# A change to a kernel

A Trainium2 kernel in raw Bass. Each change is traced through the code before it is run; then its result is given, and at the end why.

## The inputs

From the reference program:

~~~python
D_MODEL = 1024
BATCH = 1
SEQ = 512
DEPTH = 1
CHUNK = 64
Q_BLOCK = 128
CONV_DIM = D_MODEL // 2
CONV_WIDTH = 3
N_HEADS = 8
NOPE_DIM = 64
ROPE_DIM = 32
V_DIM = 64
Q_LORA = 384
KV_LORA = 256
ROPE_THETA = 10000.0
D_FF = 2816
PLE_DIM = 256
EPS = 1e-6
QK_DIM = NOPE_DIM + ROPE_DIM
SPLIT_SIZES = (CONV_DIM, CONV_DIM, CONV_DIM, Q_LORA, KV_LORA, ROPE_DIM, D_MODEL, D_MODEL)
N_IN = CONV_DIM * 3 + Q_LORA + KV_LORA + ROPE_DIM + 2 * D_MODEL
DEPTH_2 = 2
N_A_LAYERS = DEPTH_2 // 2
N_B_LAYERS = DEPTH_2 - N_A_LAYERS
MEM_LEN = 256
MEM_HEADS = 4
MEM_HEAD_DIM = 64
MEM_W = MEM_HEADS * MEM_HEAD_DIM
MIX_W = D_MODEL
MAIN_W = MIX_W - MEM_W
GLA_HEADS = 4
GLA_DV = MAIN_W // GLA_HEADS
GLA_DK = GLA_DV // 2
GLA_RANK = 16
GLA_GATE_NORM = 16.0
GLA_CHUNK = 16
NSA_HEADS = 12
NSA_GROUPS = 4
NSA_HEAD_DIM = MAIN_W // NSA_HEADS
NSA_REP = NSA_HEADS // NSA_GROUPS
CMP_BLOCK = 32
CMP_STRIDE = 16
CMP_HIDDEN = 128
SEL_BLOCK = 64
SEL_TOPK = 16
WINDOW = 512
Q_BLOCK_2 = 64
def setup_inputs(seed=0):
    out = dict(first_inputs(seed))
    for name, value in second_inputs(seed + 1).items():
        if name != "x":
            out[name + "_2"] = value
    return out
def setup_inputs(seed=0):
    import zlib
    import numpy as np
    out = dict(_drawn_inputs(seed))
    spreads = {}
    factors = {'g_q_lat': 8.0,
     'g_kv_lat': 7.558,
     'b_ffn_conv': 7.341,
     'mem_2': 2.972,
     'norm_mix_2': 8.0,
     'norm_mem_2': 8.0,
     'w_mem_kv_2': 2.954,
     'norm_ffn_2': 8.0,
     'conv_b_2': 8.0,
     'gla_w_gate_up_2': 4.158,
     'gla_b_gate_2': 37.217,
     'gla_out_norm_2': 8.0,
     'kv_norm_2': 24.841,
     'cmp_pos_2': 32.265,
     'cmp_b1_2': 176.815,
     'cmp_b2_2': 200.0,
     'rel_bias_2': 12.988,
     'final_norm_2': 22.89}
    for name, (base, spread) in spreads.items():
        noise = np.random.default_rng([zlib.crc32(name.encode()), seed]).standard_normal(out[name].shape)
        drawn = base * np.exp(spread * noise) if base else spread * noise
        out[name] = jnp.asarray(drawn.astype(out[name].dtype))
    for name, factor in factors.items():
        out[name] = (out[name] * factor).astype(out[name].dtype)
    return out
~~~

## The kernel

This version passes the check below. Parts that the changes do not touch are left out, as marked.

~~~python
from contextlib import ExitStack
import numpy as np
import concourse.bass as bass
from concourse import mybir
P = 128
S = 512
TT = S // P
D = 1024
KD = D // P
EPS = 1e-6
NEG = -1e30
CONV = 512
KC_ = CONV // P
Q_LORA, KV_LORA = 384, 256
HA, NOPE, ROPE, VD = 8, 64, 32, 64
QK = NOPE + ROPE
# ... lines 17 to 21 left out
MEM = 256
MH, MDH = 4, 64
GH, GDK, GDV, GR = 4, 96, 192, 16
QUAD = 32
NH, NG, NDH = 12, 4, 64
# ... lines 27 to 31 left out
RING = 4
RAW = 2
UNIT = 1024
LEVELS = 7
SW = (1 + 2 + 3 + 4) * P
LAG = 2
# ... lines 38 to 51 left out
NSA_ORDER = [(REP * (2 * t + g) + r) for t in range(NG // 2) for r in range(REP) for g in range(2)]
def _pack(blocks):
    units, at = [], UNIT
# ... lines 55 to 61 left out
def _cols(w, first, n=P):
# ... lines 63 to 71 left out
def weight_units(a):
# ... lines 73 to 93 left out
    at = 3 * CONV
# ... lines 95 to 98 left out
    turned = np.concatenate([r[:, h:], r[:, :h]], 1)
# ... lines 100 to 127 left out
    for first in range(2 * nk, 2 * nk + 2 * nv, 256):
# ... lines 129 to 137 left out
    heads = [w[:, NDH * x:NDH * (x + 1)] for x in NSA_ORDER]
    heads = np.concatenate(heads, 1)
# ... lines 140 to 152 left out
    at, where = 0, {}
# ... lines 154 to 162 left out
COL, N_COL = _column_layout()
# ... lines 164 to 170 left out
        at = COL[name] + shift
# ... lines 172 to 194 left out
        at = COL[f"pos{i}"]
        out[:, at:at + LP] = a["cmp_pos_2"][i].reshape(LP, P).T
        at = COL[f"w2_{i}"]
# ... lines 198 to 269 left out
class Count:
    def __init__(self, eng):
        self.eng, self.n, self.loop = eng, {}, None
    def did(self, ins, sem, wait=True):
        ins.then_inc(sem, 1)
        self.n[sem] = self.n.get(sem, 0) + 1
        if wait:
            self.eng.wait_ge(sem, self.at(sem))
# ... lines 278 to 288 left out
    def leave(self, turns):
        _, start, per = self.loop
        for sem, n in self.n.items():
            made = n - start.get(sem, 0)
            assert made == per.get(sem, 0), (sem.name, made)
            self.n[sem] = start.get(sem, 0) + turns * made
        self.loop = None
def build_program(nc, weights, x_t, p_t, mem_t, cols, rws, positions, rel, wgate, consts, chunk, buckets,
# ... lines 297 to 332 left out
    def put(name, shape, at, dt=F32):
# ... lines 334 to 343 left out
    yhi = put("yhi", [P, KC_, S], 62 * KB, F32R)
    ylo = put("ylo", [P, KC_, S], 70 * KB, F32R)
# ... lines 346 to 356 left out
    s_a = put("s_a", [P, 4, SW], 32 * KB)
    pt_a = put("pt_a", [P, 2, SW], 52 * KB)
# ... lines 359 to 402 left out
    s_2 = put("s_2", [P, 4, SW], 54 * KB)
    pt_2 = put("pt_2", [P, 2, SW], 74 * KB)
# ... lines 405 to 413 left out
    sc = ctx.enter_context(nc.psum_tensor("sc", [P, 2, S], F32))
    pp = ctx.enter_context(nc.psum_tensor("pp", [P, 2, S], F32))
    ptp, pv = pp[:, 0, :], pp[:, 1, :]
    pvs = [ptp[:, :], pv[:, :]]
    ebank = [sc[:, 0, :], sc[:, 1, :], ptp[:, :], pv[:, :]]
    epair = [sc, pp]
# ... lines 420 to 422 left out
    conv, fprod = [sc[:, 0, :], sc[:, 1, :]], ptp[:, :]
    distances = nc.dram_tensor("distances", [NH, P * TW], F32, kind="Internal").ap()
    ident, ones = const[:, 0:P], const[:, P:2 * P]
# ... lines 426 to 429 left out
    names = ("rot_ready rot_placed apart_ready in_first_x in_first_w in_next_w in_soon in_wn in_wn2 wn_ready lr_raw w_open w_first w_split out_ready out_done w_used w_hi acc_free x_ready acc_ready ss_added rs_ready rt_ready rq_ready rs_taken "
             "o_free bc_ready sc_ready pn_ready act_copied dve_copied t_ready pv_done r_ready sc_clear kc_ready qn_ready cs_scored cp_ready cr_ready cn_ready ct_ready pc_ready mq_ready zw_ready in_w1 mm_ready x_free prod_ready tap_ready y_ready yh_ready mix_ready mh_ready in_rel in_bk in_const "
             "qkv_ready lr_ready in_wg in_sums la_ready e_ready g_ready kout_ready st_ready og_ready "
# ... lines 433 to 436 left out
             "dm_ready la_raw lah_ready ml_ready me_ready mn_ready mt_ready mc_ready gn_ready o_ready keys_done mv_ready mo_hi mo_ready zeroed ya_ready ya_taken fin_ready fin_roots fin_done").split()
    sem = {n: ctx.enter_context(nc.semaphore(n)) for n in names}
# ... lines 439 to 441 left out
    zeros = rstd_m[:, :]
    def causal(heads, dest, **more):
        offs = [sum(range(i + 1)) * P for i in range(TT)]
# ... lines 445 to 451 stand in the diff
            heads = [(lambda i, hd=hd: qf[0:QK, hd, i * P:(i + 1) * P], lambda w, hd=hd: kf[0:QK, hd, w], chunkm,
                      lambda b, hd=hd: va[:, b, hd * VD:(hd + 1) * VD]) for hd in (2 * pair, 2 * pair + 1)]
            yield causal(heads, (yhi, ylo, pair))
    def memory_couples(mq, layer):
        for pair in range(MH // 2):
            items, turns = [], []
            for e in range(2):
                p, hd = slice(e * MDH, (e + 1) * MDH), 2 * pair + e
                items.append([dict(q=[mq[p, pair, i * P:(i + 1) * P]], k=mkt[layer][p, pair, :], n=MEM,
                                   bias=zeros, off=MEM * i) for i in range(TT)])
                turns.append([[dict(v=mv[layer][:, b, hd * MDH:(hd + 1) * MDH],
                                    src=[MEM * i + b * P for i in range(TT)])] for b in range(MEM // P)])
            yield dict(items=items, turns=turns, dest=(xhi, xlo, 6 + pair), opens=True, closes=True, gate=None,
                       compressed=None)
    def branch_couples():
        def half(e):
            return slice(e * NDH, (e + 1) * NDH)
        for pair in range(NH // 2):
            t = pair // REP
            for b in range(2):
                heads = [(lambda i, e=e: qn[half(e), pair, i * P:(i + 1) * P],
                          lambda keys, e=e: kn[b][half(e), t, keys], toep[:, 2 * pair + e, :],
                          lambda kb, e=e: vn[b][:, kb, (2 * t + e) * NDH:(2 * t + e + 1) * NDH]) for e in range(2)]
                yield causal(heads, (xhi, xlo, pair), opens=b == 0, closes=b == 1,
                             gate=lambda i, e, b=b, pair=pair: gt[:, i, NH * (b + 1) + 2 * pair + e:NH * (b + 1) + 2 * pair + e + 1],
                             compressed=pair if b else None)
    class Plan:
        def __init__(self, couples, before):
            n = dict(before.n) if before else dict(item=0, turn=0, act=0, dve=0, pv=0, pair=0, couple=0)
            self.first = dict(n)
            self.couples, before, latest, held = list(couples), None, None, [None, None]
            for c in self.couples:
                rounds = len(c["items"][0])
                assert rounds == TT
                c.update(item=n["item"], turn=n["turn"], pv=n["pv"], pair=n["pair"], copy={}, before=before)
                before = c
# ... lines 488 to 495 stand in the diff
                c["held"], held[c["slot"]] = held[c["slot"]], c
                c["latest"], latest = latest, c
                n["couple"] += 1
                n["pv"] += len(c["turns"][0])
# ... lines 500 to 502 left out
            self.shift = (tiles - self.first["item"]) % 4
        def bank(self, item):
            return (item + self.shift) % 4
# ... lines 506 to 519 stand in the diff
            return 0
        return max([before["pv"] + j + 1 for j in range(len(before["turns"][0]))
                    if place(before, j)[0] < a1 and a0 < place(before, j)[1]], default=0)
    def turned_of(c, j, e):
        before, x = c["held"], c["items"][e][j]
        if before is None:
            return 0
        return max([before["turn"] + 2 * k + e + 1 for k, parts in enumerate(before["turns"][e]) for y in parts
                    if any(a < x["off"] + x["n"] and x["off"] < a + P for a in y["src"])], default=0)
    plan_a = Plan(latent_couples(), None)
    branches = list(branch_couples())
    plan_2 = Plan(branches[:2] + list(memory_couples(mq2, 1)) + branches[2:], plan_a)
    block = ctx.enter_context(nc.Block(no_gpsimd_drain=False))
    @block.sync
    def _(sp):
# ... lines 535 to 559 left out
    def _(pool):
        def split(unit, j, turn, used):
            pool.wait_ge(loaded[j], turn)
            if used is not None:
# ... lines 564 to 608 left out
        def normalise(plan, s):
            for c, j in [(c, j) for c in plan.couples for j in range(TT)]:
                pool.wait_ge(sem["r_ready"], (c["item"] + 2 * j) // 2 + 1)
                for e in range(2):
                    x = c["items"][e][j]
                    p_ = s[:, 2 * c["slot"] + e, x["off"]:x["off"] + x["n"]]
                    r = stat[:, c["slot"], 2, 2 * j + e:2 * j + e + 1]
# ... lines 616 to 624 left out
        normalise(plan_a, s_a)
# ... lines 626 to 639 left out
        for pair in range(2):
# ... lines 641 to 659 left out
    def _(pe):
# ... lines 661 to 666 left out
        def bank(tile, n=S, p=P):
# ... lines 668 to 676 left out
        def open_tile(tile, turn=None):
# ... lines 678 to 689 left out
        def spread(x_hi, x_lo, arrivals=None, between=None, order=range(KD), begun=(), apart=0, early=None):
# ... lines 691 to 693 left out
            for turn, k in enumerate(order):
# ... lines 695 to 698 left out
                for m in range(WIDE):
# ... lines 700 to 708 left out
                    slot, c = un % RING, piece % 8 * P
# ... lines 710 to 714 left out
        def stationary(x_hi, x_lo, kts, tiles, n=S, fresh=0, late=None, between=None, release=False):
            nonlocal t, un
            piece = 0
            for m in range(tiles):
                open_tile(t)
                for k in range(kts):
                    if piece % 8 == 0:
                        pe.wait_ge(sem["w_split"], un + 1)
                    if m == 0 and k < fresh and (late is None or k == 0 or k > late):
                        pe.wait_ge(sem["x_ready"], xs + (k if late is None else max(k, late)) + 1)
                    if between and (m, k) in between:
                        between[m, k]()
                    slot, c = un % RING, piece % 8 * P
# ... lines 728 to 744 left out
        def led(x_hi, x_lo, kts, tiles):
            nonlocal t, un
            order = [(m, k) for k in range(kts) for m in range(WIDE)] + [(m, k) for m in range(WIDE, tiles) for k in range(kts)]
            for piece, (m, k) in enumerate(order):
# ... lines 749 to 754 left out
                slot, c = un % RING, piece % 8 * P
# ... lines 756 to 759 left out
        def stationary_loop(x_hi, x_lo, turns, groups=4, kts=KD, fresh=None):
# ... lines 761 to 763 left out
            with pe.Fori(0, turns) as i:
                for m in range(groups):
                    open_tile(t + m, i * groups + (t + m - 3))
                    for k in range(kts):
# ... lines 768 to 772 left out
                        slot, c = (un + unit) % RING, k % 8 * P
# ... lines 774 to 778 left out
        def moving(x_hi, x_lo, kts, n, tiles=TT, release=False):
            nonlocal t, un
            per = UNIT // n
            for k in range(kts):
                if k % per == 0:
                    pe.wait_ge(sem["w_split"], un + 1)
                slot, c = un % RING, k % per * n
# ... lines 786 to 803 left out
        def half_moving(half):
# ... lines 805 to 807 left out
            for k in range(KD):
                if k % 4 == 0:
                    pe.wait_ge(sem["w_split"], un + k // 4 + 1)
                slot, c = (un + k // 4) % RING, k % 4 * 256
                for i in range(2):
                    a = slice((2 * half + i) * P, (2 * half + i + 1) * P)
                    three(bank(t + i, 256), xhi[:, k, a], xlo[:, k, a], whi[:, slot, c:c + 256],
                          wlo[:, slot, c:c + 256], k == 0, k == KD - 1, half and k % 4 == 0 and i == 0,
# ... lines 816 to 818 left out
        def sum_features(n, tiles=TT, last=None, meanwhile=None):
# ... lines 820 to 826 left out
            if pairs_done:
                pe.wait_ge(sem["o_free"], pairs_done)
            for i in range(tiles):
                m = nc.tensor.matmul(pv[:, i:i + 1], sqsum[:, i * P:(i + 1) * P], ones[:, 0:1],
                                     start=last is None or i == 0, stop=last is None, skip_group_check=True)
            if meanwhile is not None:
                meanwhile()
            if last is not None:
# ... lines 835 to 840 left out
        def spread_roots(of, tiles=TT, o=pv, done="rs_ready"):
            pe.wait_ge(sem["rq_ready"], bc)
            for i in range(tiles):
                m = nc.tensor.transpose(o[:, i * P:(i + 1) * P], of[:, i:i + 1].to_broadcast([P, P]), ident)
            m.then_inc(sem[done], 1)
        def memory(layer, sums, roots):
            nonlocal t, un, xs
            _, m_hi, m_lo = mem[layer]
            mark["mem", layer] = t
            for k in range(KD):
# ... lines 851 to 857 left out
                slot, c = un % RING, k % 2 * (UNIT // 2)
                first, last = k == 0, k == KD - 1
                done = sem["acc_ready"] if last else None
                for i in range(2):
# ... lines 862 to 864 left out
                    three(bank(t + i, MEM), whi[:, slot, w], wlo[:, slot, w], m_hi[:, k, :], m_lo[:, k, :],
                          first, last, k % 2 == 0 and i == 0, done)
                w = slice(c + 2 * P, c + UNIT // 2)
                for i in range(2):
# ... lines 869 to 871 left out
                    three(bank(t + 2 + i, MH * MDH), m_hi[:, k, a], m_lo[:, k, a], whi[:, slot, w],
                          wlo[:, slot, w], first, last, done=done)
# ... lines 874 to 888 left out
        def compressed_turn(j):
# ... lines 890 to 892 left out
            for i in range(TT):
                part = slice(i * P, (i + 1) * P)
                m = nc.tensor.transpose(sc[:, j % 2, part], s_c[:, j, part], ident)
            m.then_inc(sem["ct_ready"], 1)
        def query_part(k):
            nonlocal un
            if k == 0:
                pe.wait_ge(sem["w_split"], un + 1)
                pe.wait_ge(sem["rs_taken"], bc)
                pe.wait_ge(sem["o_free"], pairs_done)
            slot, w = un % RING, slice(k * P, (k + 1) * P)
            three(pv[:, :], whi[:, slot, w], wlo[:, slot, w], xhi[:, k, :], xlo[:, k, :], k == 0, k == KD - 1, k == 0,
                  sem["mq_ready"] if k == KD - 1 else None)
            un += k == KD - 1
        def branch_part(k):
            if k == 0:
                pe.wait_ge(sem["rs_taken"], bc)
# ... lines 910 to 916 stand in the diff
            pe.wait_ge(sem["rs_taken"], bc)
            opened = t
            plan.opened(opened)
            def scores(n, j):
                c, g = plan.couple(n), n * TT + j
                if between and g in between:
                    between[g]()
                for e in range(2):
                    item = c["item"] + 2 * j + e
                    if item - plan.first["item"] < 4:
                        pe.wait_ge(sem["acc_free"], opened - (opened - 1 - plan.bank(item)) % 4)
                    else:
                        pe.wait_ge(sem["s_ready"], item - 3)
                for e in range(2):
                    x = c["items"][e][j]
                    nc.tensor.matmul(acc[:, plan.bank(c["item"] + 2 * j + e), 0:x["n"]], x["q"][0], x["k"], start=True,
                                     stop=True).then_inc(sem["sc_ready"], 1)
# ... lines 934 to 951 stand in the diff
                last = k == len(c["turns"][0]) - 1
                for e in range(2):
                    who, count = c["copy"][k, e]
                    pe.wait_ge(sem[who + "_copied"], count)
                if c["opens"] and k == 0 and pairs_done >= 2:
                    pe.wait_ge(sem["o_free"], pairs_done - 1)
                o, (c0, _) = pvs[pairs_done % 2], place(c, k)
                if last and c["compressed"] is not None:
                    pair = c["compressed"]
                    pe.wait_ge(sem["pc_ready"], pair // 2 + 1)
                    nc.tensor.matmul(o, vcw[:, pair, :], pt_c[pair // 2], start=False, stop=False, skip_group_check=True)
                for part in range(len(c["turns"][0][k])):
                    size = P * len(c["turns"][0][k][part]["src"])
                    for e in range(2):
                        m = nc.tensor.matmul(o[e * 64:e * 64 + 64, S - size:S], c["turns"][e][k][part]["v"],
                                             pts[:, e, c0:c0 + size], start=c["opens"] and k == 0,
                                             stop=c["closes"] and last, skip_group_check=True)
                    c0 += size
# ... lines 970 to 998 stand in the diff
        def feed_forward(squared):
            nonlocal xs
            squares, roots = lambda: sum_features(KD), lambda: spread_roots(root_t)
            spread(xhi, xlo, between={4: squares, 7: roots} if squared else None)
            xs += KD
            stationary(xhi, xlo, KD, 1, between=None if squared else {(0, 2): squares, (0, 4): roots})
# ... lines 1005 to 1018 left out
        stationary(xhi, xlo, KD, 1, between={(0, 2): lambda: sum_features(KD), (0, 4): lambda: spread_roots(root_t)})
# ... lines 1020 to 1028 left out
        stationary(xhi, xlo, KD, 2, between={(0, 2): lambda: sum_features(3), (0, 6): lambda: spread_roots(root_t),
                                             (1, 2): lambda: sum_features(2), (1, 6): lambda: spread_roots(root_t)})
        stationary_loop(xhi, xlo, 3)
        xs += KC_
# ... lines 1033 to 1037 left out
        moving(lathi[:, 3:5, :], latlo[:, 3:5, :], 2, HA * VD)
        mark["k"] = t
        stationary(lathi[:, 3:5, :], latlo[:, 3:5, :], 2, 4)
        stationary(yhi, ylo, KC_, KD - 1)
# ... lines 1042 to 1049 stand in the diff
        stationary(xhi, xlo, KD, KD, fresh=KD, between={(3, 0): lambda: sum_features(KD, MEM // P),
                                                        (3, 3): lambda: spread_roots(rstd_mt, MEM // P)})
        xs += KD
        memory(0, 2, 3)
# ... lines 1054 to 1057 left out
        stationary(p_hi, p_lo, 2, KD, between={(3, 0): lambda: sum_features(KD), (4, 0): lambda: spread_roots(root_t)})
# ... lines 1059 to 1065 left out
        def low_rank():
            pe.wait_ge(sem["wn_ready"], 1)
            narrow(sc[:, 0, :], wn, QUAD, sem["lr_raw"])
            spread_roots(rstd_t)
        stationary(xhi, xlo, KD, 1, between={(0, 2): lambda: sum_features(KD), (0, 4): low_rank})
# ... lines 1071 to 1099 left out
        def memory_turns(pair):
            for b in range(2):
                for e in range(2):
# ... lines 1103 to 1105 left out
                    for i in range(TT):
                        m = nc.tensor.transpose(ebank[2 * b + e][:, i * P:(i + 1) * P],
                                                s_m[pair][:, e, i, b * P:(b + 1) * P], ident)
# ... lines 1109 to 1146 left out
        def products(turn):
            nonlocal t
            part, hd = G_ROUNDS[turn]
            for j in range(2 if part < 4 else 0):
# ... lines 1151 to 1153 left out
                for i in range(TT):
                    if lv == 0:
                        m = nc.tensor.transpose(acc[:, t % 4, i * GDK:(i + 1) * GDK], fb[:, i * P:(i + 1) * P],
                                                ident[0:GDK, 0:GDK])
# ... lines 1158 to 1180 left out
        for pair in range(2):
# ... lines 1182 to 1195 left out
        for turn in range(len(G_ROUNDS)):
# ... lines 1197 to 1204 left out
        def gla_out(i):
            if i == 0:
                pe.wait_ge(sem["g_ready"], e_done - 2)
            elif i == 1:
# ... lines 1209 to 1224 left out
        def og_turn(i):
            nonlocal t
            pe.wait_ge(sem["og_ready"], i + 1)
            for first, last in ((0, 4), (4, 6)):
                open_tile(t)
                for c in range(first, last):
                    m = nc.tensor.transpose(acc[:, t % 4, (c - first) * P:(c - first + 1) * P],
                                            o_g[:, i, c * P:(c + 1) * P], ident)
                m.then_inc(sem["acc_ready"], 1)
                t += 1
        def memory_pieces():
            pe.wait_ge(sem["w_split"], un + 1)
            pe.wait_ge(sem["og_ready"], TT - 1)
            for turn, m in MEM_BEGUN:
                k, c = MEM_FIRST[turn], (turn * WIDE + m) * P
                three(sc[:, m, :], whi[:, un % RING, c:c + P], wlo[:, un % RING, c:c + P], xhi[:, k, :], xlo[:, k, :],
# ... lines 1241 to 1253 left out
        stationary(xhi, xlo, KD, 5, release=True)
# ... lines 1255 to 1258 left out
        stationary(xhi, xlo, KD, 5, between={(0, 0): lambda: sum_features(KD),
# ... lines 1260 to 1298 left out
        stationary(xhi, xlo, KD, 1)
        compressed_scores(2)
        compressed_turn(1)
# ... lines 1302 to 1309 stand in the diff
        stationary(xhi, xlo, KD, 5, release=True)
        mark["free", "nffn2"] = t
        feed_forward(True)
        sum_features(KD - 1, last=sq[:, 0, :], meanwhile=lambda: again(N_AGAIN[0]))
# ... lines 1314 to 1318 left out
    def _(dve):
# ... lines 1320 to 1325 left out
        V = nc.vector
        def take(p=P, cols_=S):
            i = t if n.loop is None else n.loop[0] * n.loop[2][sem["acc_free"]] + t
# ... lines 1329 to 1334 left out
        def did(ins):
            n.did(ins, sem["dve_step"])
        def split(hi, lo, src, gain=None):
            if gain is None:
# ... lines 1339 to 1344 left out
        def add_square(first, cols_=S, of=None):
# ... lines 1346 to 1366 left out
        def stage(gain, before):
            for k in range(KD):
                before(k)
# ... lines 1370 to 1377 left out
        def entry(gain, apart=0):
            nonlocal his
            for k in range(KD - 1):
                if k < apart:
                    dve.wait_ge(sem["apart_ready"], k + 1)
                    n.did(V.tensor_tensor(h[:, k, :], h[:, k, :], sc[:, k, :], ALU.add), sem["src_ready"])
# ... lines 1384 to 1392 left out
        def stage_after(y, post, gain, squares=True, meanwhile=None, inverted=False):
# ... lines 1394 to 1397 left out
            for k in range(KD + 1):
# ... lines 1399 to 1406 left out
                if k:
                    dve.wait_ge(sem["hi_ready"], his + k)
                    high, low, of = plain(xhi[:, k - 1, :]), xlo[:, k - 1, :], ebank[(k - 1) % 2]
                    if gain is None:
# ... lines 1411 to 1414 left out
                if meanwhile and k in meanwhile:
                    meanwhile[k]()
# ... lines 1417 to 1428 left out
        def feed_forward(which):
# ... lines 1430 to 1433 left out
            c0 = COL[which]
            a0 = ffn_seen[0]
            with dve.Fori(0, KF_ // 2) as i:
# ... lines 1437 to 1441 left out
                for pair in range(2):
# ... lines 1443 to 1448 left out
                    for half in range(2):
                        j = 2 * pair + half
                        w = [col[:, bass.ds(i * 16 + (c0 + 8 * pair + 4 * half + tap), 1)] for tap in range(2)]
# ... lines 1452 to 1460 left out
            t_add(4 * (KF_ // 2 - 1))
            ffn_seen[0] += KF_ // 2
        ffn_seen = [0]
# ... lines 1464 to 1470 stand in the diff
                c = plan.couple(at)
                for e in range(2):
                    x, item = c["items"][e][j], c["item"] + 2 * j + e
                    dve.wait_ge(sem["sc_ready"], item + 1)
                    if turned_of(c, j, e):
                        dve.wait_ge(sem["t_ready"], turned_of(c, j, e))
                    n.did(V.tensor_tensor_reduce(s[:, 2 * c["slot"] + e, x["off"]:x["off"] + x["n"]],
                                                 acc[:, plan.bank(item), 0:x["n"]], x["bias"], 1.0, 3e38, ALU.add, ALU.min,
                                                 stat[:, c["slot"], 0, 2 * j + e:2 * j + e + 1]), sem["s_ready"], False)
            def inverted(c, j):
                dve.wait_ge(sem["p_ready"], c["item"] + 2 * j + 2)
# ... lines 1482 to 1492 stand in the diff
                dve.wait_ge(sem["pv_done"], c["pv"] + len(c["turns"][0]))
                hi, lo, tile = c["dest"]
                of = pvs[c["pair"] % 2]
                did(V.tensor_copy(hi[:, tile, :], of))
                n.did(V.tensor_tensor(lo[:, tile, :], of, plain(hi[:, tile, :]), ALU.subtract),
# ... lines 1498 to 1525 stand in the diff
            dve.wait_ge(sem["mm_ready"], KD * layer + k + 1)
            n.did(V.tensor_tensor(mem[layer][2][:, k, :], ebank[k % 2][:, 0:MEM], plain(mem[layer][1][:, k, :]),
                                  ALU.subtract), sem["x_ready"])
# ... lines 1529 to 1546 left out
        def angles():
# ... lines 1548 to 1555 left out
            c1 = 6.28125
            c2 = 0.0019350051879882812
            c3 = 2 * np.pi - c1 - c2
            for part in (c1, c2, c3):
# ... lines 1560 to 1568 left out
        for i in range(KC_):
# ... lines 1570 to 1582 left out
        conv_low(KC_ - 1)
# ... lines 1584 to 1643 left out
        n.tell(sem["qkv_ready"])
# ... lines 1645 to 1647 left out
        def last_branch():
            dve.wait_ge(sem["sig_ready"], KD)
            dve.wait_ge(sem["ya_ready"], 1)
            n.did(V.tensor_tensor(sg[:, KD - 1, :], sg[:, KD - 1, :], pv, ALU.mult), sem["ya_taken"], False)
# ... lines 1652 to 1686 left out
        stage_after(y_d, "ffn_post", None, squares=False, inverted=True,
                    meanwhile={1: lambda: embedded(4, 6), 2: lambda: embedded(6, 7), 3: lambda: embedded(7, KD)})
# ... lines 1689 to 1705 left out
        def queries(i):
            a, own, third = take(), slice(0, GDK), slice(i * QUAD, (i + 1) * QUAD)
# ... lines 1708 to 1711 left out
        def keys(i):
            a, own, third = take(), slice(0, GDK), slice(i * QUAD, (i + 1) * QUAD)
# ... lines 1714 to 1719 left out
        n.did(V.tensor_tensor(lr[:, :], sc[:, 0, :], rstd[:, :], ALU.mult), sem["lr_ready"])
# ... lines 1721 to 1771 left out
        for pair in range(2):
# ... lines 1773 to 1778 left out
        for pair in range(2):
# ... lines 1780 to 1833 left out
        for turn in range(len(G_ROUNDS)):
# ... lines 1835 to 1907 left out
        did(V.tensor_tensor(pairs[:, :], ident[:, 0:3 * NH], ident[:, P // 2:P // 2 + 3 * NH], ALU.add))
# ... lines 1909 to 1918 left out
        def last_query():
            dve.wait_ge(sem["mq_ready"], 1)
            n.did(memory_query(1, pv), sem["qkv_ready"], False)
# ... lines 1922 to 1941 left out
        def compressed_inverted(j):
            dve.wait_ge(sem["cp_ready"], j + 1)
            did(V.tensor_reduce(cst[:, j, 1, :], s_c[:, j, :].rearrange("p (a b) -> p a b", b=32), AX, ALU.add))
            did(V.reciprocal(cst[:, j, 2, :], cst[:, j, 1, :]))
            r = cst[:, j, 2, :].rearrange("p (t h) -> p t h", t=TT)
            n.did(V.tensor_tensor(r, r, gt[:, :, 4 * j:4 * j + 4], ALU.mult), sem["cr_ready"], False)
# ... lines 1948 to 1967 left out
        for pair in range(NH // 2):
# ... lines 1969 to 1982 left out
        compressed_inverted(0)
        queries(WIDE + 1, WIDE + 2)
        compressed_scored(1)
        compressed_inverted(1)
        queries(WIDE + 2, WIDE + 3)
# ... lines 1988 to 1994 stand in the diff
            residual(k)
            if k < KD - 1:
                add_square(k == 0, of=sqbanks)
# ... lines 1998 to 2003 left out
    def _(act):
# ... lines 2005 to 2009 left out
        A = nc.scalar
        def load(to, what, name):
            act.dma_start(to, what).then_inc(sem[name], 16)
        def did(ins):
            n.did(ins, sem["act_step"])
# ... lines 2015 to 2024 left out
        def ahead(gain, first, last, released=True):
            nonlocal freed
            for k in range(first, last):
# ... lines 2028 to 2030 left out
                elif released:
# ... lines 2032 to 2036 left out
        def highs(gain, then_square=True, after={}):
            nonlocal src
            for k in range(KD):
# ... lines 2040 to 2042 left out
                n.did(A.activation(h[:, k, :], of, ACT.Copy), sem["act_step"], False)
                if gain is None:
                    ins = A.activation(xhi[:, k, :], of, ACT.Copy)
# ... lines 2046 to 2071 left out
        def root(count, to=root_t):
            nonlocal bc
            act.wait_ge(sem["bc_ready"], bc + 1)
            n.did(A.activation(to[:, :], pv[:, 0:to.shape[-1]], ACT.Sqrt, scale=1.0 / count, bias=C("eps")), sem["rt_ready"])
            bc += 1
        def feed_forward(which, func):
            nonlocal fed
            c0 = COL[which]
            warm(func)
            per = {sem["a_ready"]: 4, sem["v_ready"]: 2, sem["fh_ready"]: 2}
            with act.Fori(0, KF_ // 2) as i:
                n.enter(i, per)
                for pair in range(2):
                    for half in range(2):
                        j = 2 * pair + half
                        w2, b = (col[:, bass.ds(i * 16 + (c0 + 8 * pair + 4 * half + x), 1)] for x in (2, 3))
                        act.wait_ge(sem["u_ready"], i * 4 + (4 * fed + j + 1))
                        n.did(A.activation(conv[half], u[:, half, 2:], ACT.Identity, scale=w2, bias=b),
# ... lines 2090 to 2093 left out
                    n.did(A.activation(fhi[:, bass.ds(i * 2 + pair, 1), :].rearrange("p a n -> p (a n)"), fprod,
                                       ACT.Copy), sem["fh_ready"])
            n.leave(KF_ // 2)
            fed += KF_ // 2
        def softmaxes(plan, s, pts, between=None):
            def raised(at, j):
                if between and at * TT + j + 1 in between:
                    between[at * TT + j + 1]()
                c = plan.couple(at)
                for e in range(2):
                    x, item = c["items"][e][j], c["item"] + 2 * j + e
                    act.wait_ge(sem["s_ready"], item + 1)
                    p_ = s[:, 2 * c["slot"] + e, x["off"]:x["off"] + x["n"]]
                    st_ = stat[:, c["slot"], :, 2 * j + e:2 * j + e + 1]
# ... lines 2108 to 2136 stand in the diff
        load(col[:, 0:N_SOON], cols[:, 0:N_SOON], "in_soon")
        soon = WIDE * P
        load(wraw[:, 0, 0:soon], weights[0, :, 0:soon], "in_first_w")
# ... lines 2140 to 2149 left out
        for i in range(KC_):
# ... lines 2151 to 2153 left out
            n.did(A.activation(yhi[:, i, :], conv[i % 2], ACT.Copy), sem["yh_ready"])
# ... lines 2155 to 2164 left out
        for i in range(HR):
            part = slice(i * ROPE, (i + 1) * ROPE)
            n.did(A.activation(cosr[part, :], cs[NOPE:QK, :], ACT.Copy), sem["act_step"], False)
            n.did(A.activation(sinr[part, :], cs[QK:P, :], ACT.Copy), sem["act_step"], False)
# ... lines 2169 to 2178 left out
        for i in range(HA):
            did(A.activation(kf[NOPE:QK, i, :], kpe[NOPE:QK, :], ACT.Copy, scale=-QK ** -0.5))
        def pair(to, tile, first, scale):
            act.wait_ge(sem["acc_ready"], tile + 1)
            for e in range(2):
                n.did(A.activation(to[0:NOPE, first + e, :], acc[e * NOPE:(e + 1) * NOPE, tile % 4, :], ACT.Copy, scale=scale),
# ... lines 2185 to 2196 left out
        n.tell(sem["qkv_ready"])
# ... lines 2198 to 2202 left out
        softmaxes(plan_a, s_a, pt_a, {TT: write_distances})
        act.wait_ge(sem["pv_done"], plan_a.n["pv"])
        load(mem[0][0][:, :, :], mem_t, "in_mem0")
        for i in range(KD):
            act.wait_ge(sem["mix_ready"], i + 1)
            n.did(A.activation(xhi[:, i, :], acc[:, (mark["mix"] + i) % 4, :], ACT.Copy), sem["mh_ready"])
# ... lines 2209 to 2226 left out
        def embedded(first, last):
            for k in range(first, last):
                tile = mark["down0"] + k
                act.wait_ge(sem["acc_ready"], tile + 1)
                n.did(A.activation(e[:, k, :], acc[:, tile % 4, :], ACT.Copy), sem["e_copied"], False)
# ... lines 2232 to 2237 left out
        did(A.activation(wg[:, :].rearrange("p (a b) -> p a b", b=P), ones.unsqueeze(1).to_broadcast([P, GDK * GH // P, P]),
                         ACT.Copy, scale=0.0))
# ... lines 2240 to 2259 left out
        n.did(A.activation(dm[:, :, :].rearrange(flat), dmf[:, :, :].rearrange(flat), ACT.Copy), sem["dm_ready"])
# ... lines 2261 to 2266 left out
        n.did(A.activation(lahi[:, :, :].rearrange(flat), la[:, :, :].rearrange(flat), ACT.Copy), sem["lah_ready"], False)
# ... lines 2268 to 2280 left out
        def memory_copied(pair):
            for b in range(2):
                for e in range(2):
# ... lines 2284 to 2286 left out
                    n.did(A.activation(pt_m[:, e, b, :], ebank[2 * b + e], ACT.Copy), sem["mc_ready"], False)
# ... lines 2288 to 2292 left out
        for pair in range(2):
            memory_raised(pair)
        for pair in range(2):
            memory_copied(pair)
        for turn in range(len(G_ROUNDS)):
# ... lines 2298 to 2312 left out
        for i in range(TT):
            if i + 1 < TT:
                og_squares(i + 1)
            for first, last in ((0, 4), (4, 6)):
                tile = mark["og"] + 2 * i + first // 4
                act.wait_ge(sem["acc_ready"], tile + 1)
                n.did(A.activation(xhi[:, first:last, i * P:(i + 1) * P],
                                   acc[:, tile % 4, 0:(last - first) * P].rearrange("p (c n) -> p c n", n=P),
                                   ACT.Copy), sem["hi_ready"], False)
# ... lines 2322 to 2367 left out
        def compressed_copied(j):
            act.wait_ge(sem["ct_ready"], j + 1)
            n.did(A.activation(pt_c[j], sc[:, j % 2, :], ACT.Copy), sem["pc_ready"], False)
# ... lines 2371 to 2391 left out
        n.did(A.activation(tmp[:, :], ptp, ACT.Copy), sem["fin_ready"], False)
# ... lines 2393 to 2428 left out
~~~

## The check

Each version is built for the chip and then run in the instruction-level simulator with its race detector on. The run must end, and the outputs must be finite and agree with the reference within bounds. A version can fail by a data race, a semaphore race, a deadlock, NaN or inf, wrong values, a read of memory that it has not written, or a refusal by the build. The simulator fills memory that was never written with NaN and refuses most reads of bytes that still belong to an earlier tile.

## Change 1, to the kernel above

~~~diff
--- before.py
+++ after.py
@@ -445,7 +445,7 @@
         items = [[dict(q=[q(i)], k=k(slice(0, (i + 1) * P)), n=(i + 1) * P, bias=bias[:, S - (i + 1) * P:S],
                        off=offs[i]) for i in range(TT)] for q, k, bias, v in heads]
         turns = [[[dict(v=v(b), src=[offs[i] + b * P for i in range(b, TT)]) for b in together]
-                  for together in ((0,), (1, 3), (2,))] for q, k, bias, v in heads]
+                  for together in ((0,), (2,), (1, 3))] for q, k, bias, v in heads]
         return dict(items=items, turns=turns, dest=dest, opens=True, closes=True, gate=None, compressed=None) | more
     def latent_couples():
         for pair in range(HA // 2):
@@ -488,8 +488,8 @@
                 n["item"] += 2 * rounds
                 for k in range(len(c["turns"][0])):
                     for e in range(2):
-                        who = "dve" if e and k < 2 else "act"
-                        n[who] += 1
+                        who = "dve" if e and k == len(c["turns"][0]) - 1 else "act"
+                        n[who] += not (e and aside(c, k))
                         c["copy"][k, e] = who, n[who]
                         n["turn"] += 1
                 c["slot"] = n["couple"] % 2
@@ -506,14 +506,21 @@
         def couple(self, n):
             return self.couples[n] if 0 <= n < len(self.couples) else None
         def steps(self):
-            return range(len(self.couples) + LAG + 1)
+            return range(len(self.couples) + LAG)
         def stages(self, n):
-            return self.couple(n), self.couple(n - LAG), self.couple(n - LAG - 1)
+            return self.couple(n), self.couple(n - LAG)
     def third(c):
         return c is not None and len(c["turns"][0]) == 3
     def place(c, k):
         sizes = [P * sum(len(x["src"]) for x in parts) for parts in c["turns"][0]]
         return sum(sizes[:k]), sum(sizes[:k + 1])
+    def aside(c, k):
+        return third(c) and k == 1
+    def turned(c, k, e):
+        c0, c1 = place(c, k)
+        if aside(c, k):
+            return pvs[(c["pair"] + 1) % 2][:, e * (S // 2):e * (S // 2) + c1 - c0]
+        return sc[:, e, 0:c1 - c0]
     def readers(c, k):
         before, (a0, a1) = c["latest"], place(c, k)
         if before is None:
@@ -910,7 +917,7 @@
             slot, c = (un - 1) % RING, (KC_ + k) * P
             three(pv[:, :], whi[:, slot, c:c + P], wlo[:, slot, c:c + P], yhi[:, k, :], ylo[:, k, :], k == 0, k == KC_ - 1,
                   done=sem["ya_ready"] if k == KC_ - 1 else None)
-        def attention(plan, s, pts, between=None, meanwhile=None):
+        def attention(plan, s, pts, between=None, meanwhile=None, first_turn=None):
             nonlocal pairs_done
             if e_done:
                 pe.wait_ge(sem["g_ready"], e_done)
@@ -934,18 +941,22 @@
                 if meanwhile and g in meanwhile:
                     meanwhile[g]()
             def turn(c, k):
+                if aside(c, k) and c["pair"]:
+                    pe.wait_ge(sem["o_free"], c["pair"])
+                if aside(c, k) and c is plan.couples[0]:
+                    first_turn()
                 for e in range(2):
                     items, blocks = c["items"][e], [a for x in c["turns"][e][k] for a in x["src"]]
                     pe.wait_ge(sem["pn_ready"], c["item"] + 2 * (len(items) - 1) + e + 1)
-                    if k:
-                        who, count = c["copy"][k - 1, e]
+                    if k and not aside(c, k):
+                        who, count = c["copy"][0, e]
                         pe.wait_ge(sem[who + "_copied"], count)
-                    elif c["before"]:
+                    elif c["before"] and not k:
                         before = c["before"]
                         who, count = before["copy"][len(before["turns"][0]) - 1, e]
                         pe.wait_ge(sem[who + "_copied"], count)
                     for b, a in enumerate(blocks):
-                        m = nc.tensor.transpose(sc[:, e, b * P:(b + 1) * P], s[:, 2 * c["slot"] + e, a:a + P], ident)
+                        m = nc.tensor.transpose(turned(c, k, e)[:, b * P:(b + 1) * P], s[:, 2 * c["slot"] + e, a:a + P], ident)
                     m.then_inc(sem["t_ready"], 1)
             def values(c, k):
                 nonlocal pairs_done
@@ -970,29 +981,19 @@
                 m.then_inc(sem["pv_done"], 1)
                 pairs_done += last and c["closes"]
             for n in plan.steps():
-                c, b, a = plan.stages(n)
+                c, b = plan.stages(n)
                 if b:
-                    turn(b, 0)
+                    for k in range(len(b["turns"][0])):
+                        turn(b, k)
                 if c:
                     scores(n, 0)
                     scores(n, 1)
-                elif third(a):
-                    values(a, 2)
                 if b:
-                    turn(b, 1)
-                    if not c:
-                        values(b, 0)
+                    for k in range(len(b["turns"][0])):
+                        values(b, k)
                 if c:
                     scores(n, 2)
                     scores(n, 3)
-                if third(b):
-                    turn(b, 2)
-                if c and third(a):
-                    values(a, 2)
-                if c and b:
-                    values(b, 0)
-                if b:
-                    values(b, 1)
             pe.wait_ge(sem["s_ready"], plan.n["item"])
             pe.wait_ge(sem["act_copied"], plan.n["act"])
             pe.wait_ge(sem["dve_copied"], plan.n["dve"])
@@ -1042,8 +1043,8 @@
         pe.wait_ge(sem["qkv_ready"], 2)
         pe.wait_ge(sem["rot_placed"], 16 * 2 * HA)
         assert un == U_LATENT
-        attention(plan_a, s_a, pt_a, {LAG * TT: lambda: pe.wait_ge(sem["ya_taken"], 1)},
-                  {g: lambda g=g: branch_part(g) for g in range(KC_)})
+        attention(plan_a, s_a, pt_a, None,
+                  {g: lambda g=g: branch_part(g) for g in range(KC_)}, lambda: pe.wait_ge(sem["ya_taken"], 1))
         mark["mix"] = t
         led(yhi, ylo, KC_, KD)
         xs += HA // 2
@@ -1302,8 +1303,8 @@
         assert un == U_BRANCH - 1
         meanwhile = {g: lambda g=g: query_part(g) for g in range(KD)}
         attention(plan_2, s_2, pt_2, {C_TURN: lambda: compressed_turn(2), LAG * TT - 1: lambda: pe.wait_ge(sem["pc_ready"], 3),
-                                      2 * TT: lambda: pe.wait_ge(sem["qkv_ready"], 3),
-                                      3 * TT: lambda: pe.wait_ge(sem["qkv_ready"], 4)}, meanwhile)
+                                      2 * TT: lambda: pe.wait_ge(sem["qkv_ready"], 3)}, meanwhile,
+                  lambda: pe.wait_ge(sem["qkv_ready"], 4))
         assert un == U_BRANCH
         spread(xhi, xlo, {k: xs + i + 1 for i, k in enumerate(MEM_SECOND)}, order=MEM_SECOND)
         xs += (NH + MH) // 2
@@ -1464,7 +1465,7 @@
         def t_add(k):
             nonlocal t
             t += k
-        def softmaxes(plan, s, pts, between=None):
+        def softmaxes(plan, s, pts, between=None, first=None):
             def scored(at, j):
                 if between and at * TT + j in between:
                     between[at * TT + j]()
@@ -1482,11 +1483,13 @@
                 n.did(V.reciprocal(stat[:, c["slot"], 2, 2 * j:2 * j + 2], stat[:, c["slot"], 1, 2 * j:2 * j + 2]),
                       sem["r_ready"], False)
             def copied(c, k):
+                if c["copy"][k, 1][0] != "dve":
+                    return
                 dve.wait_ge(sem["t_ready"], c["turn"] + 2 * k + 2)
                 c0, c1 = place(c, k)
                 if readers(c, k):
                     dve.wait_ge(sem["pv_done"], readers(c, k))
-                n.did(V.tensor_copy(pts[:, 1, c0:c1], sc[:, 1, 0:c1 - c0]), sem["dve_copied"], False)
+                n.did(V.tensor_copy(pts[:, 1, c0:c1], turned(c, k, 1)), sem["dve_copied"], False)
             def output(c):
                 if not c["closes"]:
                     return
@@ -1498,28 +1501,26 @@
                       sem["x_ready"])
                 n.tell(sem["o_free"])
             for at in plan.steps():
-                c, b, a = plan.stages(at)
+                c, b = plan.stages(at)
                 latest = plan.couple(at - 1)
-                if b:
-                    copied(b, 0)
+                if at == LAG and first is not None:
+                    first()
                 if latest:
                     inverted(latest, 2)
+                if b:
+                    copied(b, len(b["turns"][0]) - 1)
                 if c:
                     scored(at, 0)
                     scored(at, 1)
-                if b:
-                    copied(b, 1)
                 if latest:
                     inverted(latest, 3)
+                if b:
+                    output(b)
                 if c:
                     scored(at, 2)
                     inverted(c, 0)
                     scored(at, 3)
                     inverted(c, 1)
-                if third(a):
-                    output(a)
-                if b and not third(b):
-                    output(b)
         def memory_low(layer, k):
             if k == 0:
                 mark["memory x", layer] = n.at(sem["x_ready"])
@@ -1988,7 +1989,7 @@
         give(memory_query(0, take()))
         n.tell(sem["qkv_ready"])
         compressed_scored(2)
-        softmaxes(plan_2, s_2, pt_2, {2: lambda: compressed_inverted(2), KD: last_query})
+        softmaxes(plan_2, s_2, pt_2, {2: lambda: compressed_inverted(2)}, last_query)
         entry("nffn2")
         feed_forward("ffn2")
         for k in range(KD):
@@ -2108,29 +2109,32 @@
                     n.did(A.activation(p_, p_, ACT.Exp, scale=-1.0, bias=st_[:, 0, :], accum_out=st_[:, 1, :]),
                           sem["p_ready"], False)
             def copied(c, k):
+                c0, c1 = place(c, k)
+                if aside(c, k):
+                    act.wait_ge(sem["t_ready"], c["turn"] + 2 * k + 2)
+                    if readers(c, k):
+                        act.wait_ge(sem["pv_done"], readers(c, k))
+                    both = pvs[(c["pair"] + 1) % 2].rearrange("p (e n) -> p e n", e=2)
+                    n.did(A.activation(pts[:, :, c0:c1], both, ACT.Copy), sem["act_copied"], False)
+                    return
                 for e in range(2):
                     if c["copy"][k, e][0] != "act":
                         continue
                     act.wait_ge(sem["t_ready"], c["turn"] + 2 * k + e + 1)
-                    c0, c1 = place(c, k)
                     if readers(c, k):
                         act.wait_ge(sem["pv_done"], readers(c, k))
-                    n.did(A.activation(pts[:, e, c0:c1], sc[:, e, 0:c1 - c0], ACT.Copy), sem["act_copied"], False)
+                    n.did(A.activation(pts[:, e, c0:c1], turned(c, k, e), ACT.Copy), sem["act_copied"], False)
             warm(ACT.Exp)
             for at in plan.steps():
-                c, b, _ = plan.stages(at)
+                c, b = plan.stages(at)
                 if b:
-                    copied(b, 0)
+                    for k in range(len(b["turns"][0])):
+                        copied(b, k)
                 if plan.couple(at - 1):
                     raised(at - 1, 3)
-                if b:
-                    copied(b, 1)
                 if c:
                     raised(at, 0)
                     raised(at, 1)
-                if third(b):
-                    copied(b, 2)
-                if c:
                     raised(at, 2)
         def tiles(x, count=KD):
             return [x[:, k, :] for k in range(count)]
~~~

### Trace

1. Hunks in order.
   - `causal`: the turn grouping becomes (0), (2), (1,3).
   - `Plan`: owner and count of each copy (`act_copied`, `dve_copied`).
   - `steps`/`stages`: one stage fewer. New `aside` and `turned` put turn 1 in a bank of `pp`.
   - PE `attention`: new `first_turn`, an `o_free` wait, other copy waits, and all turns and values of one couple inside one step.
   - PE calls: `ya_taken` and `qkv_ready` 4 move into `first_turn`.
   - DVE `softmaxes`: `first`, only the last copy, `output` earlier. `last_query` becomes `first`.
   - ACT `softmaxes`: one activation copies both heads of the aside turn, and all copies precede `raised`.

2. Shapes. Turn 0 has 4 source tiles, turn 1 has i=2,3, and turn 2 has 3+1. `place` gives 0:512, 512:768, 768:1280, and SW is 1280. For the aside turn `turned` returns columns e*256 to e*256+256 of a 512-column bank. ACT's `both` is [128,2,256], as is `pts[:, :, 512:768]`. The value product for block 2 has size 256 and writes columns 256:512, which are rows i=2,3. In the last turn `c0` walks 768 to 1152 (block 1, columns 128:512), then 1152 to 1280 (block 3, columns 384:512). The indices agree.

3. Accumulation. Turn 0 covers all 512 columns with `start`, so bits are set everywhere for both 64-partition halves. The last turn now has two parts with `stop` true. The Trainium skill's PSUM page says `last_mm` behaves as 0x0, and `skip_group_check=True` stands on these matmuls. The compressed product still lands before the last parts with start=False. Nothing clears the output bank between them if the aside bank is the other one, taken next.

4. Which bank does the aside transpose overwrite? Output of pair q is in `pvs[q % 2]`, aside in `pvs[(q + 1) % 2]`. For a branch pair, b=0 leaves a partial sum in `pvs[q%2]` and b=1's aside goes to the other bank, so the sum survives. The first couple of pair q+1 puts its aside into `pvs[q%2]`, after `pe.wait_ge(sem["o_free"], c["pair"])`, value q+1. DVE tells `o_free` once per closing couple, after the waited `x_ready` instruction, so outputs 0..q have been read. Plan_2 starts at pair 4, matching the four outputs of plan_a.

5. Does a value product overwrite an aside still being read? Where pair q has an aside, pair q+1 writes `pvs[(q+1)%2]`, last used by that aside. `values(c, 1)` of pair q waited for the ACT copy of that aside. PE issues the later matmuls after that wait. For two asides in a row in one bank (b=0, b=1) the same wait lies between. No bank conflict there either.

6. Copy counts, a third couple from act=0, dve=0: k0e0 act 1, k0e1 act 2, k1e0 act 3, k1e1 adds nothing and records act 3, k2e0 act 4, k2e1 dve 1. ACT executes two copies, one combined, one: four increments. DVE returns unless the owner is dve and is called with the last k: one. A memory couple gives act 1,2,3 and dve 1, and the code performs the same. `aside` is defined before `plan_a` is made. End waits on `plan.n` can be met.

7. `sc` reuse. `turn(c,2)` waits `copy[0,e]`, both ACT. Turn 1 never touched `sc`, so skipping it is right. `turn(c,0)` waits the previous couple's last copies, act for e=0 and dve for e=1. Memory's turn 1 waits `copy[0,e]`. `t_ready` indices remain turn+2k+e+1 and PE issues k=0,1,2 in that order. The combined copy waits for 2k+2, both halves.

8. `pts` overwrites. `readers` takes the latest previous overlap. After a memory couple (0:512, 512:1024), turn 2 at 768:1280 overlaps memory's second turn, whose `pv_done` value exceeds every older one, so 1024:1280 is also safe. Memory turn 1 after a branch overlaps its turns 1 and 2, and max takes the later. `pv_done` comes after both heads, which covers the two-head write.

9. `s` overwrites. DVE `scored` waits `turned_of` against `held`, recomputed from the new grouping. j=0 (off 0) waits turn 0. j=3 (off 768, n 512: blocks 768, 896, 1024, 1152) reaches turn 2. PE issues all turns of couple n-2 before `scores(n, 0)`.

10. Cycle check, middle step n, b=n-2.
   - PE turns need `pn_ready` for j=3 of b, hence DVE `inverted(b,3)`, in step n-1.
   - ACT copies need these turns and old `pv_done`. The DVE copy needs turn 2, after `inverted(n-1,2)`, whose `p_ready` comes from `raised(n-1,2)` in ACT's step n-1.
   - PE `scores(n,0)` and `(n,1)` need scored items of couple n-1, j=2,3, already done.
   - ACT `raised(n-1,3)` follows its copies. DVE `inverted(n-1,3)` waits for it after scoring 0,1.
   - `output(b)` needs values, which need copies made earlier. PE values precede `scores(n,2)`, and DVE scores 2 after output. No cycle.
   `r_ready` order stays j=2,3 of n-1, then 0,1 of n, which is Pool's order.

11. Ends. Steps 0 and 1 have no b. With N couples, step N handles b=N-2 and the last couple's j=3, and step N+1 handles b=N-1. All outputs occur, and DVE and ACT loops agree.

12. `first_turn` in plan_2. PE reaches the first aside at step 2, after `query_part(7)` in step 1 (g=7). DVE calls `first()` at at==2 before `copied(b, last)`. Had `last_query` stayed at key 8, DVE would have blocked on turn 2 ahead of it. The move avoids this. `qkv_ready` 3 is told before softmaxes, 4 by `last_query`, which has read `pv`.

13. `first_turn` in plan_a. PE waits `ya_taken` at step 2 before turn 2. DVE's `last_branch` is passed in the call among left-out lines. A key of 8 would be a deadlock, because `copied(b,2)` now precedes `scored(2,0)`. A key up to 7 is served in step 0 or 1. `ya_ready` is raised at g=3, and the unchanged call fits a key soon after. The key itself is not printed.

14. `compressed_turn(2)` on `sc` bank 0: PE waits `pc_ready` 3 at g=7, before step 2's turn 0. It still closes.

15. Weighing: the riskiest access is the aside transpose into the other `pp` bank. The `o_free` wait on `c["pair"]` closes it, with `first_turn` closing the first couple. The only residue is the unseen key of `last_branch`, a possible deadlock. The forecast is that the version passes.

Verdict before the run: it passes the check (chance of passing: 86 in 100).

### Result

The version passed the check. It also gave the right result on a Trainium2 chip.

## Why change 1 passed

A near version failed with a data race:

~~~text
PsumBankConflict: PSUM bank conflict (core 0): Activation READ(pp) and the earlier PE WRITE(pp) both use PSUM bank 7, partitions 0-31, and nothing orders them: the earlier instruction is PE instruction #1084 and engine Activation is only synchronized with PE instructions through #1082.
Prior Instruction I-1869 :  PE Matmult out=[dt.float32@pp_set+896:[[1024, 128], [1, 128]]] in=[dt.float32@const_57_set:[[256, 128], [1, 128]], dt.float32@s_a_98_set+2304:[[5120, 128], [1, 128]]] start_tensor_calc=True stop_tensor_calc=True is_transpose=True tile_size=(128, 128) tile_position=(0, 0)  update:S[t_ready]++1
[cut]
~~~

From that version to this one (the hunks that bear on the fault; one other is left out):

~~~diff
--- before.py
+++ after.py
@@ -490,5 +490,5 @@
                     for e in range(2):
                         who = "dve" if e and k == len(c["turns"][0]) - 1 else "act"
-                        n[who] += 1
+                        n[who] += not (e and aside(c, k))
                         c["copy"][k, e] = who, n[who]
                         n["turn"] += 1
@@ -515,7 +515,9 @@
         sizes = [P * sum(len(x["src"]) for x in parts) for parts in c["turns"][0]]
         return sum(sizes[:k]), sum(sizes[:k + 1])
+    def aside(c, k):
+        return third(c) and k == 1
     def turned(c, k, e):
         c0, c1 = place(c, k)
-        if third(c) and k == 1:
+        if aside(c, k):
             return pvs[(c["pair"] + 1) % 2][:, e * (S // 2):e * (S // 2) + c1 - c0]
         return sc[:, e, 0:c1 - c0]
@@ -2109,9 +2110,16 @@
                           sem["p_ready"], False)
             def copied(c, k):
+                c0, c1 = place(c, k)
+                if aside(c, k):
+                    act.wait_ge(sem["t_ready"], c["turn"] + 2 * k + 2)
+                    if readers(c, k):
+                        act.wait_ge(sem["pv_done"], readers(c, k))
+                    both = pvs[(c["pair"] + 1) % 2].rearrange("p (e n) -> p e n", e=2)
+                    n.did(A.activation(pts[:, :, c0:c1], both, ACT.Copy), sem["act_copied"], False)
+                    return
                 for e in range(2):
                     if c["copy"][k, e][0] != "act":
                         continue
                     act.wait_ge(sem["t_ready"], c["turn"] + 2 * k + e + 1)
-                    c0, c1 = place(c, k)
                     if readers(c, k):
                         act.wait_ge(sem["pv_done"], readers(c, k))
~~~

The easiest place to break is the aside turn. `turned` puts both heads into one PSUM bank, `pvs[(c["pair"] + 1) % 2]`, in columns 0:256 and 256:512. Before the change each head had its own `sc` bank.

The near version copied each head after its own `t_ready` count. ACT could therefore read the first half while PE wrote the second. Its message fits this. The PE write at pp+896 is 512+256+128: the `pv` bank, second head, second block. Its source, s_a+2304, is 1280+1024, the second head at offset 1024. ACT was synchronized only through #1082, while the writer is #1084. The ACT read is not printed, so the first-head copy is likely the other party.

This version waits `act.wait_ge(sem["t_ready"], c["turn"] + 2 * k + 2)` and copies both halves at once. `n[who] += not (e and aside(c, k))` keeps the planned `act_copied` count equal to that single increment. The deciding rule is in the message and in the Trainium skill's PSUM page: two engines must be ordered per bank and quadrant, even on disjoint columns.

Other uses of the bank are ordered, among others, by `o_free` at `c["pair"]`, by the copy wait in `values`, and by `first_turn`.

The trace in hindsight. The forecast was right. Step 7 holds the deciding fact, "The combined copy waits for 2k+2, both halves", but gives it no weight and never says that separate waits would collide inside one bank. Steps 4 and 5 settle the bank's use between couples, and step 6 settles the copy counts. Step 15 ranked the `o_free` wait as the main protection, although the near run broke on the bank shared by two heads. Step 13 rested on the unprinted key of `last_branch`; the pass settles that no deadlock arises there.

To carry over. When outputs that had separate PSUM banks are packed into one bank and share a quadrant, check that the reader waits for the last write to that bank and quadrant, not just to its own columns, or that the later write waits for the reader, and that the planned copy counts follow any merged copy.
